# A change to a kernel

A Trainium2 kernel in raw Bass. Each change is traced through the code before it is run; then its result is given, and at the end why.

## The inputs

From the reference program:

~~~python
D_MODEL = 1024
BATCH = 1
SEQ = 512
DEPTH = 1
N_MIXERS = 2
RMS_EPS = 1e-6
MLA_HEADS = 8
QK_NOPE_DIM = 128
QK_ROPE_DIM = 64
V_HEAD_DIM = 128
Q_LORA_RANK = 384
KV_LORA_RANK = 256
ROPE_THETA = 10000.0
Q_BLOCK = 128
MLA_WIDTH = MLA_HEADS * V_HEAD_DIM
MLA_QK_DIM = QK_NOPE_DIM + QK_ROPE_DIM
MLA_IN_WIDTH = Q_LORA_RANK + KV_LORA_RANK + QK_ROPE_DIM + MLA_WIDTH
HYENA_WIDTH = D_MODEL
HYENA_ORDER = 2
SHORT_CONV = 3
POS_EMB_DIM = 33
POS_BANDS = (POS_EMB_DIM - 1) // 2
FILTER_HIDDEN = 64
N_DIRS = 2
DECAY_TARGET = 1e-2
FAST_DECAY_PCT = 0.3
SLOW_DECAY_PCT = 1.5
MIN_DECAY = math.log(DECAY_TARGET) / SLOW_DECAY_PCT
MAX_DECAY = math.log(DECAY_TARGET) / FAST_DECAY_PCT
FILTER_OUT_GAIN = 0.05
HYENA_IN_WIDTH = (HYENA_ORDER + 1) * HYENA_WIDTH + HYENA_WIDTH
GLA_HEADS = 4
GLA_DK = D_MODEL // 2
GLA_DV = D_MODEL
GLA_GATE_RANK = 16
GLA_TAU = 16.0
GLA_CHUNK = 64
DSA_HEADS = 8
DSA_HEAD_DIM = 128
DSA_LATENT = 256
IDX_HEADS = 8
IDX_DIM = 64
DSA_TOPK = 256
def setup_inputs(seed=0):
    out = dict(first_inputs(seed))
    for name, value in second_inputs(seed + 1).items():
        if name != "x":
            out[name + "_2"] = value
    return out
def setup_inputs(seed=0):
    import zlib
    import numpy as np
    out = dict(_drawn_inputs(seed))
    spreads = {}
    factors = {'l0_norm': 8.0,
     'l0_q_norm': 8.0,
     'l0_kv_norm': 8.0,
     'final_norm': 10.643,
     'gla_w_gate_up_2': 3.104,
     'gla_b_gate_2': 8.0,
     'gla_norm_g_2': 19.182,
     'dsa_kv_norm_g_2': 4.52,
     'norm2_g_2': 8.96}
    for name, (base, spread) in spreads.items():
        noise = np.random.default_rng([zlib.crc32(name.encode()), seed]).standard_normal(out[name].shape)
        drawn = base * np.exp(spread * noise) if base else spread * noise
        out[name] = __import__('jax').numpy.asarray(drawn.astype(out[name].dtype))
    for name, factor in factors.items():
        out[name] = (out[name] * factor).astype(out[name].dtype)
    return out
~~~

## The kernel

This version passes the check below. Parts that the changes do not touch are left out, as marked.

~~~python
from contextlib import ExitStack
import numpy as np
import concourse.bass as bass
from concourse import mybir
F32 = mybir.dt.float32
F32R = mybir.dt.float32r
U32 = mybir.dt.uint32
ALU = mybir.AluOpType
ACT = mybir.ActivationFunctionType
AXX = mybir.AxisListType.X
P = 128
T = 512
# ... lines 13 to 17 left out
FILL = -1e38
TAKEN = -3e38
ND = 3
# ... lines 21 to 26 stand in the diff
RING = 3
LN = 16448
GLA_STEPS = [("project", 0), ("project", 1), ("mix", 0), ("project", 2), ("mix", 1), ("project", 3), ("mix", 2),
             ("mix", 3)]
VEC = {}
_at = 0
for _name, _n in (("l0_norm", 8), ("l0_q_norm", 3), ("l0_kv_norm", 2), ("final_norm", 8), ("c_2", 8),
                  ("b_ada_2", 48), ("norm1_g_2", 8), ("gla_b_gate_2", 4), ("gla_norm_g_2", 8),
                  ("dsa_kv_norm_g_2", 2), ("norm2_g_2", 8), ("final_norm_g_2", 8)):
# ... lines 36 to 43 stand in the diff
        + [("w_gla", 3 * h + j, ITEM) for what, h in GLA_STEPS for j in (range(2) if what == "project" else (2,))]
        + [("w_iq", i, ITEM) for i in range(2)] + [("w_dkv", 0, ITEM)]
        + [(name, i, ITEM) for i in range(4) for name in ("w_za", "w_ba")]
# ... lines 47 to 51 left out
IT = {}
for _i, (_name, _k, _) in enumerate(PLAN):
    IT[_name, _k] = _i
SPLIT = [_i for _i, _item in enumerate(PLAN) if _item[0] != "w_ada"]
TURN = {_i: _n for _n, _i in enumerate(SPLIT)}
class Sig:
    def __init__(self, sem, by=1):
        self.sem, self.by, self.n, self.at, self.counting = sem, by, 0, {}, True
    def begin(self):
        self.n, self.counting = 0, False
    def of(self, step):
        self.n += self.by
        if self.counting:
            assert step not in self.at, step
            self.at[step] = self.n
        assert self.at[step] == self.n, step
        return self.sem
    def __getitem__(self, step):
        return self.sem, self.at.get(step, 1) if self.counting else self.at[step]
    def all(self):
        return self.sem, max(self.at.values(), default=0)
class Waits:
    def __init__(self, engine):
        self.engine, self.passed = engine, {}
    def wait_ge(self, *steps):
        for sem, value in steps:
            if self.passed.get(sem.name, 0) < value:
                self.passed[sem.name] = value
                self.engine.wait_ge(sem, value)
class Counted:
    def then_inc(self, sem, by=1):
        return self
    def matmul(self, *args, **kwargs):
        return self
    def wait_ge(self, *args):
        return self
# ... lines 88 to 92 left out
        self.free, self.of = free, {}
    def fill(self, q, step):
        b, emptied = self.free.pop(0)
        self.of[step] = b
        for sig, name in emptied:
            q.wait_ge(sig[name])
        return b
    def give(self, step, *emptied):
        self.free.append((self.of[step], emptied))
class Local:
    def __init__(self, L, at=0):
        self.L, self.at = L, at
# ... lines 105 to 118 left out
    def __init__(self, base, n, first=0):
        self.base, self.n, self.first = base, n, first
# ... lines 121 to 123 left out
def build(nc, ins, out):
    ctx = ExitStack()
    with ctx:
# ... lines 127 to 141 left out
        skT = sb("skT", 256)
# ... lines 143 to 148 left out
        dsa_banks, mix_banks, pq_banks, u_banks, v_banks = (Banks(free) for _ in range(5))
        gates = nc.dram_tensor("gates", (NG, P, 4 * TD), F32).ap()
        hidden = nc.dram_tensor("hidden", (NG, P, 4 * TD), F32).ap()
        def C(name):
            o, n = CONST[name]
            return cst[:, o:o + n]
        def V(name, j):
            o, _ = VEC[name]
# ... lines 157 to 161 left out
        ident, ones, iota = C("ident"), C("ones"), C("iota")
        rel, reset = C("rel"), C("reset")
# ... lines 164 to 169 left out
        in_vec, in_cst, in_rope, in_rel = (sig(n, 16) for n in ("in_vec", "in_cst", "in_rope", "in_rel"))
# ... lines 171 to 187 left out
        pe_pq, act_pq, dve_pq = (sig(n) for n in ("pe_pq", "act_pq", "dve_pq"))
        pe_u, act_u, dve_u = (sig(n) for n in ("pe_u", "act_u", "dve_u"))
# ... lines 190 to 199 left out
        def before(i, half):
            if TURN[i] < 2:
                return ()
            s, step = spent[SPLIT[TURN[i] - 2], half]
            return (s[step],)
        def by_half(i):
            name, k, _ = PLAN[i]
            return name not in ("l0_uq", "l0_ukv") and not (name == "w_gla" and k % 3 == 1)
        def load_raw(e, q, i):
            name, k, _ = PLAN[i]
# ... lines 210 to 221 left out
        def split_lo(e, q, i, halves=(0, 1)):
            (hi, lo), src, n = hi_lo(i), raw_at(i), PLAN[i][2] // 2
            for half in halves:
                s = slice(half * n, half * n + n)
                q.wait_ge(in_raw[i % NR][i], act_hi[i, half], *before(i, half))
                e.tensor_tensor(lo[:, s], src[:, s], F(hi[:, s]), ALU.subtract).then_inc(dve_lo.of((i, half)))
# ... lines 228 to 257 left out
        def copy(e, dst, src):
            return e.activation(dst, src, ACT.Copy)
        loc = Local(L)
        cq, ckv, kpe, gate = loc(1536), loc(1024), loc(T), loc(4096)
# ... lines 262 to 273 left out
        def sync_l0(e, q):
# ... lines 275 to 281 left out
            e.dma_start(cst[:, 0:384], ins["consts"][:, 0:384]).then_inc(in_cst.of("cst"), 16)
# ... lines 283 to 334 left out
        def scalar_l0(e, q):
            for k in range(8):
                q.wait_ge(dve_l0["x gain", k])
                copy(e, X(k)[0], l0_xn[k % 2]).then_inc(act_l0.of(("x", k)))
# ... lines 339 to 348 left out
            for ch in range(15):
                if ch > 1:
                    split_hi(e, q, ch // 2 + 1, (ch % 2,))
                if ch == 1:
# ... lines 353 to 355 left out
                    copy(e, R, l0_banks.of["x root"]).then_inc(act_l0.of("R"))
                for j in (() if ch == 0 else (0, 1) if ch == 1 else (ch,)):
                    if j < 5:
                        q.wait_ge(dve_l0["leave", j], pe_l0["c sum", j - 2] if j >= 2 else pe_l0["x sum"])
                        e.activation(l0_sq[j % 2], latent(j), ACT.Square).then_inc(act_l0.of(("c square", j)))
                    elif j >= 7:
                        g = gate[:, (j - 7) * T:(j - 6) * T]
                        q.wait_ge(dve_l0["leave", j])
                        e.activation(g, g, ACT.Silu).then_inc(act_l0.of(("gate", j - 7)))
                if ch == 8:
                    q.wait_ge(dve_l0["c mean", 0], dve_l0["c mean", 1])
                    e.activation(stat_b[:, 0:8], stat_b[:, 0:8], ACT.Sqrt).then_inc(act_l0.of("c root"))
                    for j in range(5):
                        q.wait_ge(dve_l0["c norm", j])
                        copy(e, CQ(j)[0], latent(j)).then_inc(act_l0.of(("c", j)))
            split_hi(e, q, 8, (1,))
            split_hi(e, q, 9)
        def vector_l0(e, q):
            q.wait_ge(in_vec["vec"])
            for k in range(8):
# ... lines 376 to 381 left out
                e.tensor_tensor(lo, l0_xn[k % 2], F(hi), ALU.subtract).then_inc(dve_l0.of(("x", k)))
# ... lines 383 to 385 left out
            for ch in range(15):
                if ch > 1:
                    split_lo(e, q, ch // 2 + 1, (ch % 2,))
                if ch == 1:
                    q.wait_ge(pe_l0["x sum"])
                    e.tensor_scalar(stat_a[:, 0:4], l0_banks.of["x sum"][:, 0:4], 1.0 / 1024, EPS, ALU.mult,
                                    ALU.add).then_inc(dve_l0.of("x mean"))
# ... lines 393 to 397 left out
                for j in (() if ch == 0 else (0, 1) if ch == 1 else (ch,)):
                    q.wait_ge(pe_l0["in", j])
                    b = l0_banks.of["in", j]
                    if j < 5:
                        e.tensor_tensor(latent(j), b, R, ALU.mult).then_inc(dve_l0.of(("leave", j)))
                    elif j == 5:
                        e.tensor_tensor(kpe, b, cosT, ALU.mult).then_inc(dve_l0.of(("leave", j)))
                    elif j == 6:
                        e.tensor_tensor(l0_pet, b, sinT, ALU.mult).then_inc(dve_l0.of(("leave", j)))
                        q.wait_ge(dve_l0["leave", j])
                        e.tensor_tensor(kpe, kpe, l0_pet, ALU.add).then_inc(dve_l0.of("k turned"))
                        q.wait_ge(dve_l0["k turned"])
                        e.tensor_tensor(kpe, kpe, R, ALU.mult).then_inc(dve_l0.of("kpe"))
                    else:
                        e.tensor_tensor(gate[:, (j - 7) * T:(j - 6) * T], b, R, ALU.mult
                                        ).then_inc(dve_l0.of(("leave", j)))
# ... lines 414 to 438 left out
            o, _ = VEC["b_ada_2"]
# ... lines 440 to 469 left out
        def tensor_mla(e, q):
# ... lines 471 to 498 left out
            def scores(hd):
                j = hd % 2
                rows = slice(64 * j, 64 * j + 64)
# ... lines 502 to 787 left out
        def tensor_gla(e, q):
# ... lines 789 to 800 left out
            def first(h):
# ... lines 802 to 823 left out
            def mix(h):
# ... lines 825 to 845 left out
                for c in range(7):
                    o = 256 * (c // 2 % 2)
                    rows = slice(64 * (c % 2), 64 * (c % 2) + 64)
# ... lines 849 to 883 left out
        def scalar_gla(e, q):
# ... lines 885 to 893 left out
            def first(h):
# ... lines 895 to 946 left out
        def vector_gla(e, q):
            split_lo(e, q, 21)
            q.wait_ge(in_rel["rel"])
            def first(h):
# ... lines 951 to 1034 left out
        def tensor_sel(e, q):
# ... lines 1036 to 1057 left out
            for qt in range(NT - 1, 0, -1):
                n = (qt + 1) * P
                for hh in range(8):
                    rows = slice(64 * (hh % 2), 64 * (hh % 2) + 64)
# ... lines 1062 to 1105 left out
        def vector_sel(e, q):
# ... lines 1107 to 1122 left out
            for qt in (3, 2, 1):
                n, acc = (qt + 1) * P, mask[qt]
                for hh in range(8):
# ... lines 1126 to 1130 left out
                    else:
                        q.wait_ge(dve_sel["index", qt, hh - 1])
                        e.scalar_tensor_tensor(acc, r, w, acc, ALU.mult, ALU.add).then_inc(dve_sel.of(("index", qt, hh)))
            def select():
                for qt in (3, 2, 1):
                    acc = mask[qt]
                    q.wait_ge(pool_sel["causal", qt])
                    for r in range(16):
                        e.max(m8, acc).then_inc(dve_sel.of(("top", qt, r)))
                        q.wait_ge(dve_sel["top", qt, r])
                        e.match_replace(acc, m8, acc, TAKEN).then_inc(dve_sel.of(("taken", qt, r)))
                        q.wait_ge(dve_sel["taken", qt, r])
# ... lines 1143 to 1187 left out
        def sync_dsa(e, q):
            q.wait_ge(pe_sel.all(), act_sel.all(), dve_sel.all())
# ... lines 1190 to 1274 left out
        def scalar_dsa(e, q):
            def head(hd):
                k = kv[hd % 2]
                if hd % 2 == 0:
                    for n in range(2):
# ... lines 1280 to 1282 left out
                        copy(e, qd[:, n * T:(n + 1) * T], dsa_banks.of["q", hd + n]).then_inc(act_dsa.of(("q", hd + n)))
                for n, name in enumerate("kv"):
# ... lines 1285 to 1287 left out
                    copy(e, k[:, n * T:(n + 1) * T], dsa_banks.of[name, hd]).then_inc(act_dsa.of((name, hd)))
# ... lines 1289 to 1303 left out
            def finish(hd):
                q.wait_ge(pe_dsa["o", hd])
                copy(e, Y(hd)[0], dsa_banks.of["o", hd]).then_inc(act_dsa.of(("y", hd)))
            q.wait_ge(pe_sel.all(), dve_sel.all(), pool_sel.all(), in_c["dsa"])
# ... lines 1308 to 1322 left out
        def vector_dsa(e, q):
# ... lines 1324 to 1346 left out
            def finish(hd):
                hi, lo = Y(hd)
                q.wait_ge(act_dsa["y", hd], pe_dsa["o", hd])
                e.tensor_tensor(lo, dsa_banks.of["o", hd], F(hi), ALU.subtract).then_inc(dve_dsa.of(("y", hd)))
# ... lines 1351 to 1361 left out
            q.wait_ge(pe_sel.all(), act_sel.all(), pool_sel.all())
# ... lines 1363 to 1375 left out
            o, _ = VEC["b_ada_2"]
            q.wait_ge(dve_dsa["ada", ADA[-1]])
            e.tensor_tensor(ada[:, 24:48], ada[:, 24:48], vec[:, o + 24:o + 48], ALU.add).then_inc(dve_dsa.of("ada bias"))
        def pool_dsa_biases(e, q):
            q.wait_ge(in_rel["rel"], pe_sel.all(), act_sel.all(), dve_sel.all())
            for hd in range(H):
                for qt in range(NT):
# ... lines 1383 to 1388 left out
                    e.tensor_tensor(p, p, mask[qt], ALU.add).then_inc(pool_dsa.of(("bias", hd, qt)))
# ... lines 1390 to 1397 left out
        def sync_mix(e, q):
            load_ahead(e, q, 64, 75)
            e.dma_start(skT[:, :], ins["skT"]).then_inc(in_keys.of("keys"), 16)
# ... lines 1401 to 1424 left out
        def scalar_mix(e, q):
            q.wait_ge(pe_dsa.all(), dve_dsa.all(), pool_dsa.all())
# ... lines 1427 to 1431 left out
            for m in range(8):
                split_hi(e, q, IT["w_bb", m // 2] + 1, (m % 2,))
                q.wait_ge(dve_mix["ym sum", m], pe_mix["zb", 7])
                copy(e, X(m)[0], YM[:, m * T:(m + 1) * T]).then_inc(act_mix.of(("ym", m)))
# ... lines 1436 to 1444 left out
        def vector_mix(e, q):
            q.wait_ge(pe_dsa.all(), act_dsa.all(), pool_dsa.all())
            for m in range(2, 8, 2):
                split_lo(e, q, IT["w_zb", m // 2] + 1)
            for m in range(8):
                g, y = G[:, m * T:(m + 1) * T], YM[:, m * T:(m + 1) * T]
                split_lo(e, q, IT["w_bb", m // 2] + 1, (m % 2,))
                q.wait_ge(pe_mix["bb", m], act_mix["zb", m])
                e.tensor_tensor(g, mix_banks.of["bb", m], g, ALU.mult).then_inc(dve_mix.of(("bb", m)))
                q.wait_ge(dve_mix["bb", m])
                e.tensor_tensor(y, y, g, ALU.add).then_inc(dve_mix.of(("ym sum", m)))
                hi, lo = X(m)
                q.wait_ge(act_mix["ym", m], dve_mix["ym sum", m])
                e.tensor_tensor(lo, y, F(hi), ALU.subtract).then_inc(dve_mix.of(("ym", m)))
            q.wait_ge(dve_dsa["ada bias"])
            for m in range(8):
                split_lo(e, q, IT["w_out", m // 2] + 1, (m % 2,))
                q.wait_ge(pe_mix["out", m])
                e.scalar_tensor_tensor(xt(m), mix_banks.of["out", m], AD(2, m), xt(m), ALU.mult, ALU.add
                                       ).then_inc(dve_mix.of(("x3", m)))
            e.scalar_tensor_tensor(mod[:, 0:8], ada[:, 32:40], 1.0, n_vec["norm2_g_2"], ALU.add, ALU.mult
                                   ).then_inc(dve_mix.of("mod"))
            q.wait_ge(pe_mix["sum"])
            e.tensor_scalar(stat_a[:, 0:4], mix_banks.of["sum"][:, 0:4], 1.0 / 1024, EPS, ALU.mult, ALU.add
# ... lines 1469 to 1474 left out
            modulate_dve(e, q, act_mix, dve_mix, mix_banks.of["R"], pe_pq)
        def pool_mix_sums(e, q):
            q.wait_ge(pe_dsa.all(), dve_dsa.all())
            for m in range(1, 7):
                q.wait_ge(act_mix["square", m], pool_mix["sum", m - 1] if m > 1 else act_mix["square", 0])
                e.tensor_tensor(mix_sum, mix_sum, mix_sq[(m - 1) % 3], ALU.add).then_inc(pool_mix.of(("sum", m)))
        low.close()
        h_tok, y_tok = sb("h_tok", 1024)[:, :], sb("y_tok", 1024)[:, :]
        row_at, row_gate, row_a = sb("row_at", P, U32)[:, :], sb("row_gate", P)[:, :], sb("row_a", P)[:, :]
        row = [sb(f"row{i}", 1024)[:, :] for i in range(RROW)]
# ... lines 1485 to 1487 left out
        def ch_sb(name, n, dt=F32):
            return choice.enter_context(nc.sbuf_tensor(name, [P, n], dt))[:, :]
# ... lines 1490 to 1497 stand in the diff
        one_hot = [room[:, n * 1024:(n + 1) * 1024].rearrange("p (s j b) -> p s j b", s=2, j=4) for n in range(2)]
        g_stage = [ch_sb(f"g_stage{n}", P * CT) for n in range(2)]
        pq_q = [h_both[:, 0:1024], room[:, 0:1024]]
        pq_s = [h_both[:, 1024:2048], room[:, 1024:2048]]
        def pick16(e, q, done, name, rows):
            for n, (x, top, at, left) in enumerate(rows):
                e.max(top[:, 0:8], x).then_inc(done.of((name, n, "top 8")))
            for n, (x, top, at, left) in enumerate(rows):
                q.wait_ge(done[name, n, "top 8"])
                e.max_index(at[:, 0:8], top[:, 0:8], x).then_inc(done.of((name, n, "at 8")))
            for n, (x, top, at, left) in enumerate(rows):
                e.match_replace(left, top[:, 0:8], x, TAKEN).then_inc(done.of((name, n, "left")))
            for n, (x, top, at, left) in enumerate(rows):
                q.wait_ge(done[name, n, "left"])
                e.max(top[:, 8:16], left).then_inc(done.of((name, n, "top 16")))
            for n, (x, top, at, left) in enumerate(rows):
                q.wait_ge(done[name, n, "top 16"])
                e.max_index(at[:, 8:16], top[:, 8:16], left).then_inc(done.of((name, n, "at 16")))
        def pick_keys(e, q, done, h, c, t0):
            s = pq_s[h % 2]
            pick16(e, q, done, ("keys", h, c, t0),
                   [(s[:, c * T + qt * P:c * T + (qt + 1) * P], v16v[:, c, qt, h, :], i16v[:, c, qt, h, :].bitcast(U32),
                     wk[:, (qt - t0) * P:(qt - t0 + 1) * P]) for qt in (t0, t0 + 1)])
        def sync_pq(e, q):
            load_ahead(e, q, 76, 83)
        def tensor_pq(e, q):
            for h in range(9):
                if h < 8:
                    i = IT["w_pq", h]
                    for c in range(2):
                        b = pq_banks.fill(q, ("q", h, c))
                        if h + c == 0:
                            flat = [pq_banks.fill(q, ("h", n)) for n in range(2)]
                            q.wait_ge(act_hi[i, c], dve_lo[i, c])
                            for k in range(8):
                                q.wait_ge(*xe_ready(k))
                                m = mul3(e, b, chunk(i, c)(k), X(k), k == 0, k == 7)
                                if k == 7:
                                    m.then_inc(pe_pq.of(("q", h, c)))
                                e.transpose(flat[k // 4][:, k % 4 * P:(k % 4 + 1) * P], out_part[k % 4][:, TD:T], ident
                                            ).then_inc(pe_pq.of(("h", k)))
                            for n in range(2):
                                pq_banks.give(("h", n), (act_pq, ("h", n)))
                        else:
                            project(e, q, b, i, c, X, xe_ready).then_inc(pe_pq.of(("q", h, c)))
                        pq_banks.give(("q", h, c), (act_pq, ("q", h, c)))
                        spent[i, c] = pe_pq, ("q", h, c)
                if h > 0:
                    p = pq_q[(h - 1) % 2]
                    q.wait_ge(in_keys["keys"])
                    for c in range(2):
                        b = pq_banks.fill(q, ("s", h - 1, c))
                        q.wait_ge(act_pq["q", h - 1, c])
                        for qt in range(NT):
                            m = mul(e, b[:, qt * P:(qt + 1) * P], p[:, c * T + qt * P:c * T + (qt + 1) * P],
                                    skT[:, c * P:(c + 1) * P], qt == 0)
                        m.then_inc(pe_pq.of(("s", h - 1, c)))
                        pq_banks.give(("s", h - 1, c), (act_pq, ("s", h - 1, c)))
        def scalar_pq(e, q):
            q.wait_ge(dve_mix.all(), pool_mix.all(), pe_pq["h", 7])
            for n in range(2):
                copy(e, h_tok[:, n * T:(n + 1) * T], pq_banks.of["h", n]).then_inc(act_pq.of(("h", n)))
            for h in range(9):
                if h < 8:
                    for c in range(2):
                        split_hi(e, q, IT["w_pq", h] + 1, (c,))
                        q.wait_ge(pe_pq["q", h, c])
                        if h >= 2:
                            q.wait_ge(pe_pq["s", h - 2, 1])
                        copy(e, pq_q[h % 2][:, c * T:(c + 1) * T], pq_banks.of["q", h, c]).then_inc(act_pq.of(("q", h, c)))
                if h > 0:
                    for c in range(2):
                        q.wait_ge(pe_pq["s", h - 1, c])
                        if h >= 3:
                            q.wait_ge(dve_pq[("keys", h - 3, 1, 2), 1, "at 16"])
                        copy(e, pq_s[(h - 1) % 2][:, c * T:(c + 1) * T], pq_banks.of["s", h - 1, c]
                             ).then_inc(act_pq.of(("s", h - 1, c)))
        def vector_pq(e, q):
            q.wait_ge(act_mix.all())
            for h in range(9):
                if h < 8:
                    split_lo(e, q, IT["w_pq", h] + 1)
                if h > 0:
                    for c in range(2):
                        q.wait_ge(act_pq["s", h - 1, c])
# ... lines 1583 to 1607 stand in the diff
                            oh = one_hot[t0 // 4 % 2]
# ... lines 1609 to 1614 stand in the diff
                stage = g_stage[ch % 2]
                q.wait_ge(pe_u["one-hot", t0])
                if ch >= 2:
                    q.wait_ge(put_gates[ch % 2][ch - 2])
                copy(e, stage.rearrange("p (b t) -> p b t", t=CT)[:, :, at:at + 4],
                     u_banks.of["gates", t0].rearrange("p (t b) -> p b t", t=4)).then_inc(act_u.of(("gates", t0)))
                if at == CT - 4:
                    q.wait_ge(act_u["gates", t0])
                    e.dma_start(gates[:, :, ch * 4 * CT:(ch + 1) * 4 * CT].rearrange("g a x -> a g x"),
                                stage.rearrange("p (g x) -> p g x", g=NG)).then_inc(put_gates[ch % 2].of(ch), 16)
# ... lines 1625 to 1648 stand in the diff
                            m = e.activation(oh[:, 1, j], oh[:, 1, j], ACT.Copy, scale=gT[:, t0 + j:t0 + j + 1])
# ... lines 1650 to 1657 stand in the diff
                pick_keys(e, q, dve_u, 7, c, t0)
# ... lines 1659 to 1704 stand in the diff
                        elif n > 1:
# ... lines 1706 to 1714 stand in the diff
                e.tensor_copy(tot[:, 0:8], bv[:, :, 0]).then_inc(dve_u.of(("most", qt)))
# ... lines 1716 to 1723 stand in the diff
                e.reciprocal(tot[:, 8:16], tot[:, 0:8]).then_inc(dve_u.of(("share", qt)))
                q.wait_ge(dve_u["share", qt])
                if qt < ND:
                    q.wait_ge(pe_u["second", qt])
# ... lines 1728 to 1737 stand in the diff
                        if t0 >= qt * P + 8:
                            q.wait_ge(pe_u["one-hot", t0 - 8])
                        e.tensor_tensor(one_hot[t0 // 4 % 2],
# ... lines 1741 to 1748 stand in the diff
                if n >= RROW:
                    q.wait_ge(dve_row[n - RROW])
                e.indirect_dma_start(row[n % RROW], None, ins["U_rows" if n < P else "V_rows"],
                                     bass.IndirectOffsetOnAxis(row_at[:, n % P:n % P + 1], 0)
                                     ).then_inc(in_row[n % RROW].of(n), 16)
        def act_rows(e, q):
            q.wait_ge(dve_row[P - 1])
            e.activation(row_a, row_a, ACT.Gelu).then_inc(act_u.of("row hidden"))
        def dve_rows(e, q):
            for n in range(P):
                t = row[n % RROW]
# ... lines 1760 to 1762 left out
                yield
            for _ in range(4):
                yield
            q.wait_ge(act_u["row hidden"], dve_u["gate", ND])
            e.tensor_tensor(row_a, row_a, row_gate, ALU.mult).then_inc(dve_u.of("row a"))
            q.wait_ge(dve_u["row a"])
            for n in range(P):
                t, a = row[n % RROW], row_a[:, n:n + 1]
                q.wait_ge(in_row[n % RROW][P + n])
                if n == 0:
                    e.tensor_scalar(y_tok, t, a, None, ALU.mult).then_inc(dve_row.of(P + n))
                else:
# ... lines 1775 to 1782 stand in the diff
                    q.wait_ge(pe_u["one-hot", TD - 4], dve_u["one-hot", TD - 4], act_u["gates", TD - 4],
                              *[put_gates[i][TD // CT - 2 + i] for i in range(2)])
                    load_group(e, q, 0)
# ... lines 1786 to 1789 left out
        def tensor_u(e, q):
            chosen = pe_select(e, q)
            for g in range(NG):
                if g == NG - 2:
                    for _ in chosen:
                        pass
                for n in range(4):
                    i, bb = IT["U", 2 * g + n // 2], n % 2
                    b = u_banks.fill(q, ("h", g, n))
                    q.wait_ge(act_hi[i, bb], dve_lo[i, bb])
                    at = chunk(i, bb)
                    for k in range(8):
                        m = mul3(e, b[:, 0:TD], at(k), X(k, 0, TD), k == 0, k == 7)
                        if k == 3:
                            next(chosen, None)
# ... lines 1805 to 1812 stand in the diff
            for g in range(NG):
                if g == NG - 2:
                    for _ in chosen:
                        pass
                for n in range(4):
                    i, bb = IT["U", 2 * g + n // 2], n % 2
                    split_hi(e, q, i + 1, (bb,))
                    next(chosen, None)
                    q.wait_ge(pe_u["h", g, n])
                    if g >= 2:
# ... lines 1823 to 1836 stand in the diff
                        pass
                for n in range(4):
# ... lines 1839 to 1852 stand in the diff
        h_ring = [sb(f"h_ring{n}", 4 * TD)[:, :] for n in range(2)] + [h_stage[0]]
        v_sq = [h_stage[1][:, n * T:(n + 1) * T] for n in range(3)]
# ... lines 1855 to 1863 left out
        def a_at(g, n, part):
            o = (g % 2 * 8 + part * 4 + n) * TD
            return ag[:, o:o + TD]
        def act_gated(e, q, g):
            h = h_ring[g % RING]
            for n in range(4):
# ... lines 1870 to 1872 left out
                copy(e, a_at(g, n, 0), h[:, n * TD:(n + 1) * TD]).then_inc(act_v.of(("a", g, n)))
                yield
        def dve_gated(e, q, g):
            h = h_ring[g % RING]
            hv = h.rearrange("p (b c t) -> p b c t", b=4, t=CT)
            gv = g_ring[g % RING].rearrange("p (c b t) -> p b c t", b=4, t=CT)
            def second(n):
                q.wait_ge(act_v["a", g, n], dve_v["gated", g, n])
                e.tensor_tensor(a_at(g, n, 1), h[:, n * TD:(n + 1) * TD], F(a_at(g, n, 0)), ALU.subtract
                                ).then_inc(dve_v.of(("a", g, n)))
            for n in range(4):
                q.wait_ge(in_gates[g % RING][g], in_hidden[g % RING][g])
                e.tensor_tensor(hv[:, n], hv[:, n], gv[:, n], ALU.mult).then_inc(dve_v.of(("gated", g, n)))
                if n > 0:
                    second(n - 1)
                yield
            second(3)
            yield
        def sync_v(e, q):
# ... lines 1892 to 1900 left out
            q.wait_ge(put_out.all(), put_gates[0].all(), put_gates[1].all(), put_hidden[0].all(), put_hidden[1].all())
        def tensor_v(e, q):
# ... lines 1903 to 1907 left out
            for g in range(NG):
                for m in range(8):
# ... lines 1910 to 1919 left out
                    if g == NG - 1:
                        q.wait_ge(dve_row[2 * P - 1])
                        e.transpose(y[m][:, TD:T], y_tok[:, m * P:(m + 1) * P], ident).then_inc(pe_v.of(("y", m)))
# ... lines 1923 to 2009 left out
        def vector_program(e):
# ... lines 2011 to 2019 left out
            rows = dve_rows(e, q)
# ... lines 2021 to 2050 left out
        def _(e):
            tensor_program(e)
        @block.scalar
        def _(e):
            scalar_program(e)
        @block.vector
        def _(e):
            vector_program(e)
        @block.gpsimd
        def _(e):
            gpsimd_program(e)
        @block.sync
        def _(e):
            sync_program(e)
_INS = ["xT", "consts", "vecs", "rope", "gate_up", "skT", "l0_in", "l0_uq", "l0_ukv", "l0_out", "w_ada", "c_rows", "w_small",
        "w_gla", "w_za", "w_ba", "w_dkv", "w_iq", "w_dq", "w_ukuv", "w_zb", "w_bb", "w_out", "w_pq", "U", "V",
        "U_rows", "V_rows"]
def layouts(inputs):
# ... lines 2069 to 2073 left out
    def sl(a0, n):
        return [slice(a0 + i * P, a0 + (i + 1) * P) for i in range(n // P)]
# ... lines 2076 to 2082 left out
    i = np.arange(P)
    consts = np.zeros((P, NCONST), f)
    consts[:, 0:128] = np.eye(P)
# ... lines 2086 to 2091 stand in the diff
    ang = (np.arange(T, dtype=f)[:, None] * inv[None, :]).astype(f)
    cos, sin = np.cos(ang).astype(f).T, np.sin(ang).astype(f).T
    r["rope"] = np.concatenate([np.concatenate([cos] * 4), np.concatenate([-sin, sin] * 2)], axis=1)
# ... lines 2095 to 2108 left out
    r["c_rows"] = np.broadcast_to(a["c_2"], (P, 1024))
# ... lines 2110 to 2115 left out
    for h in range(4):
        ch += [slice(gq + h * P, gq + (h + 1) * P), slice(gk + h * P, gk + (h + 1) * P)]
# ... lines 2118 to 2120 left out
    for name, at, n in (("w_za", za, 1024), ("w_zb", zb, 1024), ("w_dkv", dkv, 256), ("w_iq", iq, 512),
                        ("w_dq", dq, 1024)):
# ... lines 2123 to 2144 left out
~~~

## The check

Each version is built for the chip and then run in the instruction-level simulator with its race detector on. The run must end, and the outputs must be finite and agree with the reference within bounds. A version can fail by a data race, a semaphore race, a deadlock, NaN or inf, wrong values, a read of memory that it has not written, or a refusal by the build. The simulator fills memory that was never written with NaN and refuses most reads of bytes that still belong to an earlier tile. The race detector takes semaphore waits and drains, with what follows from them, as order. Queue order serves between TensorE's matmuls and transposes, except in the row-tile case below; on another engine it does not order a compute instruction's write after an earlier compute instruction's read, whatever the distance. It also counts as data races, when nothing orders them, two engines on one PSUM bank and 32-partition quadrant, reads included; two matmuls from different row tiles of one tiling mode into one bank and quadrant; and two Pool instructions in which different Q7 cores both read or both write the same 16 partitions, the cores being counted from each operand's start partition. A wait on an engine's compute instruction covers its earlier compute instructions. Most reads of SBUF or PSUM bytes last written under another tensor's name are refused, padding included.

## Change 1, to the kernel above

~~~diff
--- before.py
+++ after.py
@@ -21,6 +21,7 @@
 TD = ND * P
 BLOCKS = (3, 0, 1, 2)
 RROW = 4
+ROWS_U = 112
 CT = 32
 NR = 3
 NG = 32
@@ -36,8 +37,8 @@
     VEC[_name] = (_at, _n)
     _at += _n
 NVEC = _at
-CONST = {"ident": (0, 128), "ones": (128, 128), "iota": (256, 128), "rel": (384, 512), "reset": (896, 512)}
-NCONST = 1408
+CONST = {"ident": (0, 128), "ones": (128, 128), "iota": (256, 128), "rel": (384, 512), "reset": (896, 512), "starts": (1408, 16)}
+NCONST = 1424
 PLAN = ([("l0_in", i, ITEM) for i in range(8)]
         + [(name, i, n) for i in range(4) for name, n in (("l0_uq", 1536), ("l0_ukv", 1024))]
         + [("l0_out", i, ITEM) for i in range(4)] + [("w_small", None, ITEM)]
@@ -1490,8 +1491,11 @@
         iabT, gT = ch_sb("iabT", 2 * TD).rearrange("p (s t) -> p s t", s=2), ch_sb("gT", TD)
         room = ch_sb("room", 2048)
         cand, big = room[:, 0:1024], room[:, 1024:2048]
+        NC = 100
+        cand_h = cand[:, 0:8 * NC].rearrange("p (h x) -> p h x", h=8)
         wk, v16, i16 = ch_sb("wk", 256), ch_sb("v16", 2 * 4 * P), ch_sb("i16", 2 * 4 * P)
-        best, cidx, hi16, lo16, fi, fg, f_row = (ch_sb(n, P) for n in ("best", "cidx", "hi16", "lo16", "fi", "fg", "f_row"))
+        best, cidx, fi, fg, f_row, second_half = (ch_sb(n, P) for n in ("best", "cidx", "fi", "fg", "f_row", "second_half"))
+        bits = ch_sb("bits", 2 * P)
         tot = ch_sb("tot", 16)
         v16v = v16.rearrange("p (s t h k) -> p s t h k", s=2, t=4, h=8)
         i16v = i16.rearrange("p (s t h k) -> p s t h k", s=2, t=4, h=8)
@@ -1583,25 +1587,22 @@
                         for t0 in (0, 2):
                             if h < 8 or c + t0 == 0:
                                 pick_keys(e, q, dve_pq, h - 1, c, t0)
+        FIRST_AT, SECOND_AT, GATE_AT, CHOICE = 16, 21, 25, 26
         def pe_select(e, q):
             for _ in range(3):
                 yield
             for qt in BLOCKS:
-                for _ in range(8):
+                for n in range(CHOICE):
+                    for at, name in ((FIRST_AT, "first"), (SECOND_AT, "second"), (GATE_AT, "gate")):
+                        if n == at and qt < ND:
+                            b = u_banks.fill(q, (name, qt))
+                            q.wait_ge(dve_u[name, qt])
+                            e.transpose(b[:, 0:P], fg, ident).then_inc(pe_u.of((name, qt)))
+                            u_banks.give((name, qt), (act_u, (name, qt)))
                     yield
-                for name in ("first", "second", "gate"):
-                    for _ in range(5 if name == "gate" else 4):
-                        yield
-                    if qt < ND:
-                        b = u_banks.fill(q, (name, qt))
-                        q.wait_ge(dve_u[name, qt])
-                        e.transpose(b[:, 0:P], fg, ident).then_inc(pe_u.of((name, qt)))
-                        u_banks.give((name, qt), (act_u, (name, qt)))
-                yield
                 if qt < ND:
                     yield
                     for t0 in range(qt * P, (qt + 1) * P, 4):
-                        yield
                         b = u_banks.fill(q, ("gates", t0))
                         q.wait_ge(act_u["one-hot", t0])
                         for j in range(4):
@@ -1609,6 +1610,7 @@
                             m = mul(e, b[:, j * P:(j + 1) * P], oh[:, 0, j], oh[:, 1, j], j == 0)
                         m.then_inc(pe_u.of(("one-hot", t0)))
                         u_banks.give(("gates", t0), (act_u, ("gates", t0)))
+                        yield
         def act_select(e, q):
             def leave(t0):
                 ch, at = t0 // CT, t0 % CT
@@ -1625,24 +1627,19 @@
             for _ in range(3):
                 yield
             for qt in BLOCKS:
-                for _ in range(8):
-                    yield
-                for name in ("first", "second", "gate"):
-                    if name == "gate":
-                        yield
+                for n in range(CHOICE):
+                    if n == SECOND_AT:
                         q.wait_ge(dve_u["best", qt])
                         e.activation(fi, best, ACT.Exp).then_inc(act_u.of(("exp", qt)))
-                    for _ in range(4):
-                        yield
-                    if qt < ND:
-                        s = slice(qt * P, (qt + 1) * P)
-                        q.wait_ge(pe_u[name, qt])
-                        copy(e, gT[:, s] if name == "gate" else iabT[:, 0 if name == "first" else 1, s],
-                             u_banks.of[name, qt][:, 0:P]).then_inc(act_u.of((name, qt)))
-                yield
+                    for at, name, dst in ((FIRST_AT, "first", 0), (SECOND_AT, "second", 1), (GATE_AT, "gate", 2)):
+                        if n == at and qt < ND:
+                            s = slice(qt * P, (qt + 1) * P)
+                            q.wait_ge(pe_u[name, qt])
+                            copy(e, gT[:, s] if dst == 2 else iabT[:, dst, s], u_banks.of[name, qt][:, 0:P]
+                                 ).then_inc(act_u.of((name, qt)))
+                    yield
                 if qt < ND:
                     for t0 in range(qt * P, (qt + 1) * P, 4):
-                        yield
                         oh = one_hot[t0 // 4 % 2]
                         q.wait_ge(dve_u["one-hot", t0], act_u["gate", qt])
                         for j in range(4):
@@ -1650,8 +1647,9 @@
                         m.then_inc(act_u.of(("one-hot", t0)))
                         if t0 > qt * P:
                             leave(t0 - 4)
+                        yield
+                    leave((qt + 1) * P - 4)
                     yield
-                    leave((qt + 1) * P - 4)
         def dve_select(e, q):
             for c, t0 in ((0, 2), (1, 0), (1, 2)):
                 q.wait_ge(act_pq["s", 7, c])
@@ -1659,46 +1657,66 @@
                 yield
             q.wait_ge(dve_u[("keys", 7, 1, 2), 1, "at 16"])
             e.tensor_copy(i16, i16.bitcast(U32)).then_inc(dve_u.of("i16"))
-            q.wait_ge(dve_u["i16"])
-            cv = cand.rearrange("p (h i j) -> p h i j", h=4, i=16)
+            q.wait_ge(dve_u["i16"], pe_pq.all(), in_rel["rel"])
+            step = big[:, 0:480].rearrange("p (t h k) -> p t h k", t=4, h=8)
+            e.tensor_tensor(step, i16v[:, 0, :, :, 1:16], i16v[:, 0, :, :, 0:15], ALU.subtract).then_inc(dve_u.of("steps"))
+            q.wait_ge(dve_u["steps"])
+            e.tensor_copy(i16v[:, 0, :, :, 1:16], step).then_inc(dve_u.of("table"))
+            q.wait_ge(dve_u["table"])
             bgv = big.rearrange("p (h k j) -> p h k j", h=4, k=16)
             bg3 = big.rearrange("p (m j) -> p m j", j=16)
             bv, fv = (a.rearrange("p (h k) -> p h k", h=8) for a in (best, fi))
-            q.wait_ge(pe_pq.all())
             for n, qt in enumerate(BLOCKS):
+                va, vb = v16v[:, 0, qt], v16v[:, 1, qt]
                 if n > 1:
                     q.wait_ge(pe_u["one-hot", BLOCKS[n - 1] * P + P - 4])
+                if n > 0:
+                    q.wait_ge(dve_u[("pairs", BLOCKS[n - 1], 6), 1, "at 16"])
+                e.tensor_tensor(cand_h[:, :, 0:48].rearrange("p h (i j) -> p h i j", i=3),
+                                va[:, :, 0:3].unsqueeze(3).broadcast_to([P, 8, 3, 16]),
+                                vb.unsqueeze(2).broadcast_to([P, 8, 3, 16]), ALU.add).then_inc(dve_u.of(("rows", qt)))
+                e.tensor_tensor(cand_h[:, :, 48:NC].rearrange("p h (i j) -> p h i j", i=13),
+                                va[:, :, 3:16].unsqueeze(3).broadcast_to([P, 8, 13, 4]),
+                                vb[:, :, 0:4].unsqueeze(2).broadcast_to([P, 8, 13, 4]), ALU.add
+                                ).then_inc(dve_u.of(("columns", qt)))
+                yield 0
+                q.wait_ge(dve_u["columns", qt])
                 for h0 in range(0, 8, 2):
-                    for h in (h0, h0 + 1):
-                        e.tensor_tensor(cv[:, h % 4], v16v[:, 0, qt, h, :].unsqueeze(2).broadcast_to([P, 16, 16]),
-                                        v16v[:, 1, qt, h, :].unsqueeze(1).broadcast_to([P, 16, 16]), ALU.add
-                                        ).then_inc(dve_u.of(("pairs", qt, h)))
-                    yield
-                    q.wait_ge(dve_u["pairs", qt, h0 + 1])
                     pick16(e, q, dve_u, ("pairs", qt, h0),
-                           [(cand[:, h % 4 * 256:(h % 4 + 1) * 256], best[:, h * 16:(h + 1) * 16],
-                             cidx[:, h * 16:(h + 1) * 16].bitcast(U32), left) for h, left in ((h0, wk), (h0 + 1, skT[:, :]))])
-                    yield
+                           [(cand[:, h * NC:(h + 1) * NC], best[:, h * 16:(h + 1) * 16],
+                             cidx[:, h * 16:(h + 1) * 16].bitcast(U32), wk[:, h % 2 * P:h % 2 * P + NC]) for h in (h0, h0 + 1)])
+                    yield 0
+                    yield 0 if h0 % 4 else 1
                 q.wait_ge(dve_u[("pairs", qt, 6), 1, "at 16"])
-                e.tensor_scalar(hi16.bitcast(U32), cidx.bitcast(U32), 4, None, ALU.logical_shift_right
-                                ).then_inc(dve_u.of(("row", qt)))
-                e.tensor_scalar(lo16.bitcast(U32), cidx.bitcast(U32), 15, None, ALU.bitwise_and
-                                ).then_inc(dve_u.of(("column", qt)))
-                for s, (name, at) in enumerate((("first", hi16), ("second", lo16))):
+                bits_u, at_u = bits.bitcast(U32), cidx.bitcast(U32)
+                e.tensor_scalar(bits_u[:, 0:P], at_u, 15, None, ALU.bitwise_and).then_inc(dve_u.of(("of 16", qt)))
+                e.tensor_scalar(bits_u[:, P:2 * P], at_u, 3, None, ALU.bitwise_and).then_inc(dve_u.of(("of 4", qt)))
+                e.tensor_copy(fi, at_u).then_inc(dve_u.of(("place", qt)))
+                q.wait_ge(dve_u["place", qt])
+                e.tensor_copy(bits, bits_u).then_inc(dve_u.of(("bits", qt)))
+                e.tensor_scalar(second_half, fi, 48.0, None, ALU.is_ge).then_inc(dve_u.of(("part", qt)))
+                q.wait_ge(dve_u["part", qt])
+                e.tensor_tensor(bits[:, P:2 * P], bits[:, P:2 * P], bits[:, 0:P], ALU.subtract).then_inc(dve_u.of(("less", qt)))
+                q.wait_ge(dve_u["less", qt])
+                e.tensor_tensor(bits[:, P:2 * P], bits[:, P:2 * P], second_half, ALU.mult).then_inc(dve_u.of(("turn", qt)))
+                q.wait_ge(dve_u["turn", qt])
+                e.tensor_tensor(bits[:, 0:P], bits[:, 0:P], bits[:, P:2 * P], ALU.add).then_inc(dve_u.of(("column", qt)))
+                yield 0
+                for s, (name, at, table, compare) in enumerate((("first", fi, C("starts"), ALU.is_ge),
+                                                                ("second", bits, iota[:, 0:16], ALU.is_equal))):
                     dst = f_row if qt == ND and s == 0 else fg
-                    q.wait_ge(dve_u["column", qt])
-                    e.tensor_copy(fi, at.bitcast(U32)).then_inc(dve_u.of((name, qt, "place")))
                     for half in range(2):
                         hs = slice(64 * half, 64 * half + 64)
-                        q.wait_ge(dve_u[name, qt, "place"])
+                        q.wait_ge(dve_u["column", qt])
                         if half or s:
                             q.wait_ge(dve_u[(name, qt, "half") if half else ("first", qt)])
-                        e.tensor_tensor(bg3, fi[:, hs].unsqueeze(2).broadcast_to([P, 64, 16]),
-                                        iota[:, 0:16].unsqueeze(1).broadcast_to([P, 64, 16]), ALU.is_equal
-                                        ).then_inc(dve_u.of((name, qt, half, "equal")))
-                        q.wait_ge(dve_u[name, qt, half, "equal"])
+                        e.tensor_tensor(bg3, at[:, hs].unsqueeze(2).broadcast_to([P, 64, 16]),
+                                        table.unsqueeze(1).broadcast_to([P, 64, 16]), compare
+                                        ).then_inc(dve_u.of((name, qt, half, "match")))
+                        q.wait_ge(dve_u[name, qt, half, "match"])
                         e.tensor_tensor(bgv, bgv, i16v[:, s, qt, 4 * half:4 * half + 4, :].unsqueeze(2)
                                         .broadcast_to([P, 4, 16, 16]), ALU.mult).then_inc(dve_u.of((name, qt, half, "of")))
+                        yield 0
                         q.wait_ge(dve_u[name, qt, half, "of"])
                         if qt < ND and s:
                             q.wait_ge(pe_u["first", qt])
@@ -1706,9 +1724,9 @@
                             q.wait_ge(pe_u["gate", BLOCKS[n - 1]])
                         e.tensor_reduce(dst[:, hs], bg3, AXX, ALU.add
                                         ).then_inc(dve_u.of((name, qt) if half else (name, qt, "half")))
-                        yield
-                    yield
-                    yield
+                        yield 0
+                    if s == 0:
+                        yield 1
                 if qt == ND:
                     q.wait_ge(dve_u["second", qt])
                     e.scalar_tensor_tensor(row_at, f_row, float(P), fg, ALU.mult, ALU.add).then_inc(dve_u.of("row at"))
@@ -1716,8 +1734,7 @@
                 q.wait_ge(dve_u["most", qt])
                 e.tensor_tensor(bv, bv, tot[:, 0:8].unsqueeze(2).broadcast_to([P, 8, 16]), ALU.subtract
                                 ).then_inc(dve_u.of(("best", qt)))
-                yield
-                yield
+                yield 1
                 q.wait_ge(act_u["exp", qt])
                 e.tensor_reduce(tot[:, 0:8], fv, AXX, ALU.add).then_inc(dve_u.of(("total", qt)))
                 q.wait_ge(dve_u["total", qt])
@@ -1728,10 +1745,9 @@
                 e.tensor_tensor((fg if qt < ND else row_gate).rearrange("p (h k) -> p h k", h=8), fv,
                                 tot[:, 8:16].unsqueeze(2).broadcast_to([P, 8, 16]), ALU.mult
                                 ).then_inc(dve_u.of(("gate", qt)))
-                yield
-                yield
-                yield
-                yield
+                yield 1
+                yield 1
+                yield 1
                 if qt < ND:
                     q.wait_ge(act_u["first", qt], act_u["second", qt])
                     for t0 in range(qt * P, (qt + 1) * P, 4):
@@ -1741,8 +1757,8 @@
                                         iota.unsqueeze(1).unsqueeze(1).broadcast_to([P, 2, 4, P]),
                                         iabT[:, :, t0:t0 + 4].unsqueeze(3).broadcast_to([P, 2, 4, P]), ALU.is_equal
                                         ).then_inc(dve_u.of(("one-hot", t0)))
-                        yield
-                    yield
+                        yield 1
+                    yield 1
         def pool_rows(e, q):
             q.wait_ge(dve_u["row at"])
             for n in range(2 * P):
@@ -1775,8 +1791,6 @@
                     q.wait_ge(dve_row[P + n - 1])
                     e.scalar_tensor_tensor(y_tok, t, a, y_tok, ALU.mult, ALU.add).then_inc(dve_row.of(P + n))
                 yield
-        def select_after(j, bb):
-            return bb == 1 or j == 0
         def sync_u(e, q):
             for g in range(NG):
                 if g == NG - 2:
@@ -1805,8 +1819,7 @@
                     m.then_inc(pe_u.of(("h", g, n)))
                     u_banks.give(("h", g, n), (act_u, ("h", g, n)))
                     spent[i, bb] = pe_u, ("h", g, n)
-                    if select_after(n // 2, bb):
-                        next(chosen, None)
+                    next(chosen, None)
         def scalar_u(e, q):
             chosen, v = act_select(e, q), act_gated(e, q, 0)
             q.wait_ge(dve_pq[("keys", 6, 1, 2), 1, "at 16"], pe_pq.all())
@@ -1823,14 +1836,13 @@
                         q.wait_ge(put_hidden[g % 2][g - 2])
                     e.activation(h_stage[g % 2][:, n * TD:(n + 1) * TD], u_banks.of["h", g, n][:, 0:TD], ACT.Gelu
                                  ).then_inc(act_u.of(("h", g, n)))
-                    if select_after(n // 2, bb):
-                        next(chosen, None)
+                    next(chosen, None)
                     if g == NG - 1:
                         next(v, None)
                 q.wait_ge(act_u["h", g, 3])
                 e.dma_start(hidden[g], h_stage[g % 2]).then_inc(put_hidden[g % 2].of(g), 16)
         def vector_u(e, q, rows):
-            chosen, v = dve_select(e, q), dve_gated(e, q, 0)
+            chosen, v, taken = dve_select(e, q), dve_gated(e, q, 0), 0
             for g in range(NG):
                 if g == NG - 2:
                     for _ in chosen:
@@ -1839,14 +1851,16 @@
                     i, bb = IT["U", 2 * g + n // 2], n % 2
                     split_lo(e, q, i + 1, (bb,))
                     next(chosen, None)
-                    if select_after(n // 2, bb):
-                        next(chosen, None)
-                    if g >= 4:
-                        next(rows, None)
+                    light = next(chosen, 1)
+                    for _ in range((1 + n % 2 if light else n % 2) if g >= 4 else 0):
+                        if taken < ROWS_U:
+                            taken += 1
+                            next(rows, None)
                     if g == NG - 1:
                         next(v, None)
             for _ in v:
                 pass
+            assert taken == ROWS_U
         choice.close()
         ag = sb("ag", 2 * 8 * TD, F32R)
         g_ring = [sb(f"g_ring{n}", 4 * TD)[:, :] for n in range(RING)]
@@ -2086,6 +2100,7 @@
     consts[:, 128:256] = 1.0
     consts[:, 256:384] = i[None, :]
     consts[:, 384:896] = i[:, None] + 384 - np.arange(512)[None, :]
+    consts[:, 1408:1424] = [0, 16, 32] + [48 + 4 * j for j in range(13)]
     consts[:, 896:1408] = (np.arange(512) % 64 != 0)[None, :]
     r["consts"] = consts
     inv = (1.0 / (f(10000.0) ** (np.arange(0, 64, 2, dtype=f) / f(64)))).astype(f)
~~~

### Trace

1. Hunks in order.
- `ROWS_U = 112`: budget of `next(rows)` calls in `vector_u`.
- `CONST` gains `starts` (1408, 16); `NCONST` 1424.
- `cand_h`: 8 heads × 100 in `room[:, 0:800]`. `hi16`, `lo16` give way to `second_half` (128) and `bits` (256).
- `pe_select`: 26 slots a block, transposes at 16, 21, 25; yield moved after the one-hot matmuls.
- `act_select`: Exp at slot 21, copies at 16, 21, 25; yields moved.
- `dve_select`: differences of `i16v[:, 0]` staged in `big`; 100 candidates a head; new index decode; `wk` as the only `left`; yields carry 0 or 1.
- `select_after` removed: two `next(chosen)` per (g, n) on three engines.
- `vector_u`: rows paced by `light`, `assert taken == ROWS_U`.
- Host fills `consts[:, 1408:1424]`.

2. Is the candidate set complete? Values are sorted by `pick16`, so pair (i, j) can be in the top 16 only if (i+1)(j+1) ≤ 16. For i ≥ 3 that gives j ≤ 3. Rows 0–2 × 16 = 48, rows 3–15 × 4 = 52, total 100 = `NC`. Covered.

3. Decode. Place p: for p < 48, column = p & 15; otherwise p & 3, since 48 is a multiple of 4. The code forms `of16 + (of4 − of16)·(p ≥ 48)`. p = 37: column 5. p = 61: 13 + (1 − 13) = 1; candidate 48 + 4·3 + 1 is row 6, column 1. Row: `is_ge` against starts 0, 16, 32, 48, 52, 56, 60, 64… is true for 7 entries at p = 61, and the differences telescope to `i16[6]`. All small integers, exact in fp32.

4. Is `starts` loaded? The printed DMA covers `cst[:, 0:384]` only. The load behind `in_rel["rel"]` is left out; the diff does not alter it and adds the wait `in_rel["rel"]` before the first read. Its column range cannot be checked.

5. Vector slots within a block (code before each yield): 0 candidates; 1, 3, 5, 7 `pick16` with an empty slot after each, so slots 1–8; 9 decode; 10–13 "first" (match/of, reduce, twice), done at 13; 14 empty; 15–18 "second", done at 18; 19 "best"; 20 total, share, "gate"; 21, 22 empty. That is 23 slots, not 26. TensorE and ScalarE use `CHOICE` = 26. Recount: slot 0; each h0 has two yields, 8 in all; decode 1; first 4 + 1; second 4; best 1; 3 last: 1+8+1+5+4+1+3 = 23. So VectorE runs 3 slots ahead per block. With one-hot: VectorE 23 + 33 = 56, TensorE 26 + 1 + 32 = 59, ScalarE 26 + 33 = 59.

6. Does the lead close a cycle? Global slot s maps to unit u = s // 2, u = 4g + n. Block 3: VectorE slots 3–25, ScalarE 3–28. VectorE's `q.wait_ge(act_u["exp", 3])` is at slot 23 (u 11, second call). ScalarE issues that Exp at slot 3 + 21 = 24, first call of u 12, after `split_hi` for item i+1. Before it, ScalarE in u 11 waits `pe_u["h", 2, 3]`, which needs `dve_lo[i, 1]` for u 11; VectorE split that in u 9, as `split_lo(i + 1, bb)` runs two units ahead. In u 12 `split_hi` waits (by `before`, as `split_lo` does; its body is left out) on the matmuls of item TURN−2, that is u 10, done. Exp needs "best" at slot 22. No cycle for block 3.

7. Block 0: VectorE starts at 26, ScalarE and TensorE at 29. VectorE: first done at 39; second's first reduce at 26 + 16 = 42 (u 21, first call) waits `pe_u["first", 0]`. TensorE issues it at 29 + 16 = 45, u 22 second call, after the matmuls of u 22. Those need `dve_lo` split in u 20: issued before slot 42. `act_hi` for u 22 comes in ScalarE's u 20, which needs only PE's u 19. It holds.

8. VectorE slot 46 (u 23, first call) waits `act_u["exp", 0]`, issued at ScalarE slot 50, u 25 first call. VectorE has by then issued `split_lo` in u 23, serving PE's u 25. ScalarE must pass u 24: it waits `pe_u["h"]` of u 24, split in u 22, available. At slot 45 it copies "first", available. Slot 50 Exp needs "best" at 45. But `fi` is overwritten only then; Exp is issued, and then ScalarE waits `pe_u["second", 0]` at PE slot 50, inside u 25 at k == 3, with its weights split in u 23. It holds. VectorE also waits `pe_u["second", 0]` in slot 46: reachable.

9. VectorE slot 49 (26 + 23; u 24, second call) begins with `q.wait_ge(act_u["first", qt], act_u["second", qt])`, met at ScalarE slot 50. It writes one-hot 0; slot 50 one-hot 4; slot 51 (u 25, second call) has t0 = 8 and waits `pe_u["one-hot", 0]`. TensorE issues that at 29 + 27 = 56: u 28, first call, at k == 3, after `q.wait_ge(act_hi[i, bb], dve_lo[i, bb])` for u 28.

10. That `dve_lo` comes from `split_lo` at the head of VectorE's u 26. VectorE is blocked in u 25, having split only up to PE's u 27. So VectorE waits on `pe_u["one-hot", 0]`, and TensorE waits on a split VectorE issues after that wait. Check of the mapping: unit u has i = base + u // 2, bb = u % 2; `split_lo(i + 1, bb)` in u serves u + 2; u 28 is served in u 26. Slot 51 = 2·25 + 1. A cycle.

11. The finding rests on 23 versus 26, so the yields are recounted against the diff context. In the `h0` loop: `yield 0` and `yield 0 if h0 % 4 else 1`, two per trip, four trips: 8. In each half: two yields. `FIRST_AT` = 16 against "first" done at 13, `SECOND_AT` = 21 against "best" at 19, `GATE_AT` = 25 against "gate" at 20. The unchanged context lines between the diff's hunks here hold no yields. With 26 slots VectorE's t0 = 8 would fall at 57, after PE's 56; with 23 it falls at 51. PE's start: 3 yields, then 26 yields in block 3; the 30th call (slot 29) runs n = 0 of block 0; n = 25 at 54; bare `yield` at 55; first one-hot at 56. The count stands.

12. Remaining places. The assert: VectorE's generator ends at slot 26 + 3·56 = 194, u 97; from then `light` defaults to 1. From u 16, odd units give at least 1 row and one-hot stretches are light, so about 1.5 rows a unit over most of 112 units exceeds 112; the cap makes `taken` 112. Before the cycle: the `wk` halves are reused with `left` writes after `dve_u` waits; "rows" for block 0 waits the previous "at 16"; `fi` is rewritten at "place" after "gate" of block 3 read it, and waits in between, "at 16" among them, are on later `dve_u` instructions, which cover earlier ones. `step` in `big` follows `act_pq["s", 7, 1]` and the pick waits. Space grows by 128 floats, 512 bytes.

13. Weighing. The cycle of steps 9–10 is fixed by program order on VectorE and TensorE and is met on every schedule, in block 0's one-hot phase. The unseen range of the `starts` load would come earlier but rests on an unprinted line. The forecast is a deadlock.

Verdict before the run: it deadlocks (chance of passing: 7 in 100).

### Result

The version deadlocked.

~~~text
DeadlockException: Deadlock detected!
simulate(): machine quiescent with 33 timeline(s) still parked — deadlock:
  core 0 I-13848: parked on SemWait { wait: SyncWait { sync_type: semaphore, id: 162, ant_name: Some("pe_u"), wait_mode: sem_ge_imm, wait_value: Some(32), wait_reg: None }, receive_overhead_ns: 8 }
  core 0 I-18462: parked on SemWait { wait: SyncWait { sync_type: semaphore, id: 162, ant_name: Some("pe_u"), wait_mode: sem_ge_imm, wait_value: Some(32), wait_reg: None }, receive_overhead_ns: 7 }
  core 0 I-21124: parked on SemWait { wait: SyncWait { sync_type: semaphore, id: 169, ant_name: Some("dve_row"), wait_mode: sem_ge_imm, wait_value: Some(8), wait_reg: None }, receive_overhead_ns: 8 }
  core 0 I-22455: parked on SemWait { wait: SyncWait { sync_type: semaphore, id: 131, ant_name: Some("dve_lo"), wait_mode: sem_ge_imm, wait_value: Some(166), wait_reg: None }, receive_overhead_ns: 0 }
  core 0 I-5744: parked on SemWait { wait: SyncWait { sync_type: semaphore, id: 131, ant_name: Some("dve_lo"), wait_mode: sem_ge_imm, wait_value: Some(165), wait_reg: None }, receive_overhead_ns: 29 }
[cut]
~~~

## Trying a fix

Steps 9 and 10 found it. In the message `pe_u` 32 is `("one-hot", 0)`, for which VectorE waits in unit 25; `dve_lo` 165 fits TensorE's parked split. `dve_row` 8 agrees: seven rows were taken. VectorE needs the three slots that `CHOICE` counts.

~~~diff
--- before.py
+++ after.py
@@ -1749,4 +1749,7 @@
                 yield 1
                 yield 1
+                yield 1
+                yield 1
+                yield 1
                 if qt < ND:
                     q.wait_ge(act_u["first", qt], act_u["second", qt])
~~~

All three engines now spend 59 slots on each one-hot block. VectorE's wait at `t0` = 8 falls at slot 57, after TensorE's slot 56, and later blocks keep that distance. The generators end at slot 206, before the drain at 240, and `taken` still reaches 112. No buffer grows. The risk is a race or wrong value that the deadlock hid, or the unprinted range of the `starts` load; block 3 already passed its reads. Chance of passing: 82 in 100.

The patched version passed the check.

The run confirms that 26 slots a block on VectorE end the deadlock, and it bears out the forecast's cap of 112 and the decode; the 59 slots are counted from the code; the patched version was not run on a chip. The patch cures the cycle without adding a wait. It gives up the shorter VectorE block: three more slots without selection work. Lowering `CHOICE` to 23 with `GATE_AT` at 22 is another place, untried.

## Why change 1 failed

The rule comes from the code: `split_lo(e, q, i + 1, (bb,))` leads TensorE by two units, so VectorE may wait only on what TensorE issues no more than two units later. The same kind of waits stood in the earlier kernel, protected by yield counts that kept the engines in step.

A chip would hang too (not run): the Trainium skill, "Debugging Trainium Hangs", lists unsatisfiable semaphore waits as a cause of hangs.

The trace in hindsight. Steps 5, 9, 10 and 11 decided it, and their slot counts hold.

Step 12's "Space grows by 128 floats, 512 bytes" omits the 16 floats of `starts`: 144 floats, 576 bytes, if `cst` follows `NCONST` (its allocation is left out).

Step 4 (the load behind `in_rel`) and step 6 (the body of `split_hi`) rested on left-out lines. The patched version differs from the failing one only in three yields, so in the simulator `starts` is loaded and the decode is right. `taken == ROWS_U` already held in the failing version, since it was built and ran. The runs showed no second fault.

To carry over. When several engines step through parallel generators paced by yields, and a change rewrites the yields or a slot constant, count the yields per block on every engine. Then place each cross-engine wait by slot and check that its producer needs nothing the waiter issues later.
